# A change to a kernel

A Trainium2 kernel in Tile. Each change is traced through the code before it is run; then its result is given, and at the end why.

## The reference

~~~python
import jax, jax.numpy as jnp
from jax import lax
import numpy as np
D_MODEL = 1024
BATCH = 1
SEQ = 2048
DEPTH = 2
HEAD_DIM = 64
ATTN_W = D_MODEL // 2
N_Q_HEADS = ATTN_W // HEAD_DIM
N_KV_HEADS = N_Q_HEADS // 4
GQA_GROUP = N_Q_HEADS // N_KV_HEADS
KV_W = N_KV_HEADS * HEAD_DIM
CONV_W = D_MODEL // 4
CONV_HEADS = CONV_W // HEAD_DIM
CONV_K = 3
FFT_W = D_MODEL // 4
FFT_GROUP_DIM = 64
FFT_GROUPS = FFT_W // FFT_GROUP_DIM
MIX_W = ATTN_W + CONV_W + FFT_W
IN_SIZES = (ATTN_W, KV_W, KV_W, ATTN_W, CONV_W, CONV_W, CONV_W, CONV_W, FFT_W, FFT_W)
IN_W = sum(IN_SIZES)
GRID_W = 64
ROPE_THETA = 10000.0
ROPE_HALF = HEAD_DIM // 2
Q_BLOCK = 128
RMS_EPS = 1e-6
LN_EPS = 1e-5
DEEPNORM_ALPHA = (2 * DEPTH) ** 0.25
DEEPNORM_BETA = (8 * DEPTH) ** -0.25
ADA_SCALE = 0.1
kernel_name = "hybrid_parallel_heads_deepnorm_encoder"
def _layer_norm(x, eps):
    xf = x.astype(jnp.float32)
    mu = jnp.mean(xf, axis=-1, keepdims=True)
    xc = xf - mu
    var = jnp.mean(xc * xc, axis=-1, keepdims=True)
    return (xc * lax.rsqrt(var + eps)).astype(x.dtype)
def _rms_norm(x, gain):
    xf = x.astype(jnp.float32)
    y = xf * lax.rsqrt(jnp.mean(xf * xf, axis=-1, keepdims=True) + RMS_EPS)
    return (y * gain.astype(jnp.float32)).astype(x.dtype)
def _axial_angles(seq_len):
    rows = seq_len // GRID_W
    row_pos = jnp.repeat(jnp.arange(rows, dtype=jnp.float32), GRID_W)
    col_pos = jnp.tile(jnp.arange(GRID_W, dtype=jnp.float32), rows)
    inv_freq = 1.0 / (ROPE_THETA ** (jnp.arange(0, ROPE_HALF, 2, dtype=jnp.float32) / ROPE_HALF))
    return row_pos[:, None] * inv_freq, col_pos[:, None] * inv_freq
def _rope_half(x, ang):
    cos = jnp.cos(ang)[:, None, :].astype(x.dtype)
    sin = jnp.sin(ang)[:, None, :].astype(x.dtype)
    x1, x2 = jnp.split(x, 2, axis=-1)
    return jnp.concatenate([x1 * cos - x2 * sin, x2 * cos + x1 * sin], axis=-1)
def _axial_rope(x, row_ang, col_ang):
    xr, xc = jnp.split(x, 2, axis=-1)
    return jnp.concatenate([_rope_half(xr, row_ang), _rope_half(xc, col_ang)], axis=-1)
def _attention(q, k, v):
    b, s = q.shape[0], q.shape[1]
    nb = s // Q_BLOCK
    scale = HEAD_DIM ** -0.5
    qg = q.reshape(b, nb, Q_BLOCK, N_KV_HEADS, GQA_GROUP, HEAD_DIM).transpose(1, 0, 2, 3, 4, 5)
    def block(qb):
        scores = jnp.einsum('bqkgd,bskd->bkgqs', qb, k,
                            preferred_element_type=jnp.float32) * scale
        p = jax.nn.softmax(scores, axis=-1).astype(v.dtype)
        return jnp.einsum('bkgqs,bskd->bqkgd', p, v)
    o = lax.map(block, qg)
    return o.transpose(1, 0, 2, 3, 4, 5).reshape(b, s, ATTN_W)
def _short_conv(u, w):
    s = u.shape[1]
    pad = CONV_K // 2
    up = jnp.pad(u, ((0, 0), (pad, pad), (0, 0)))
    return sum(up[:, j:j + s, :] * w[j] for j in range(CONV_K))
def _fourier(u, f_mix):
    b, s = u.shape[0], u.shape[1]
    ug = u.reshape(b, s, FFT_GROUPS, FFT_GROUP_DIM).astype(jnp.float32)
    f = jnp.fft.fft2(ug, axes=(1, 3), norm='ortho').real.astype(u.dtype)
    f = jnp.einsum('bsgc,gcd->bsgd', f, f_mix)
    return f.reshape(b, s, FFT_W)
def _split_indices():
    return np.cumsum(np.array(IN_SIZES))[:-1].tolist()
def setup_inputs(seed: int = 0) -> dict:
    key = jax.random.key(seed)
    ks = jax.random.split(key, 12)
    f32 = jnp.float32
    x = jax.random.normal(ks[0], (BATCH, SEQ, D_MODEL), f32)
    c = jax.random.normal(ks[1], (BATCH, D_MODEL), f32)
    w_ada = jax.random.normal(ks[2], (DEPTH, D_MODEL, 3 * D_MODEL), f32) * (D_MODEL ** -0.5) * ADA_SCALE
    b_ada = jax.random.normal(ks[3], (DEPTH, 3 * D_MODEL), f32) * 0.01
    w_in = jax.random.normal(ks[4], (DEPTH, D_MODEL, IN_W), f32) * (D_MODEL ** -0.5)
    q_gain = 1.0 + 0.05 * jax.random.normal(ks[5], (DEPTH, HEAD_DIM), f32)
    k_gain = 1.0 + 0.05 * jax.random.normal(ks[6], (DEPTH, HEAD_DIM), f32)
    conv_w = jax.random.normal(ks[7], (DEPTH, CONV_K, CONV_W), f32) * (CONV_K ** -0.5)
    f_mix = jax.random.normal(ks[8], (DEPTH, FFT_GROUPS, FFT_GROUP_DIM, FFT_GROUP_DIM), f32) * (FFT_GROUP_DIM ** -0.5)
    w_out = jax.random.normal(ks[9], (DEPTH, MIX_W, D_MODEL), f32) * (MIX_W ** -0.5) * DEEPNORM_BETA
    ln_g = 1.0 + 0.05 * jax.random.normal(ks[10], (DEPTH, D_MODEL), f32)
    ln_b = 0.01 * jax.random.normal(ks[11], (DEPTH, D_MODEL), f32)
    return {"x": x, "c": c, "w_ada": w_ada, "b_ada": b_ada, "w_in": w_in,
            "q_gain": q_gain, "k_gain": k_gain, "conv_w": conv_w, "f_mix": f_mix,
            "w_out": w_out, "ln_g": ln_g, "ln_b": ln_b}
def reference(x, c, w_ada, b_ada, w_in, q_gain, k_gain, conv_w, f_mix, w_out, ln_g, ln_b):
    b, s, _ = x.shape
    row_ang, col_ang = _axial_angles(s)
    split_idx = _split_indices()
    for l in range(DEPTH):
        mod = c @ w_ada[l] + b_ada[l]
        shift, scale, gate = jnp.split(mod, 3, axis=-1)
        h = _layer_norm(x, LN_EPS) * (1.0 + scale[:, None, :]) + shift[:, None, :]
        proj = h @ w_in[l]
        q, k, v, g_a, cu, cb, cc, g_c, fu, g_f = jnp.split(proj, split_idx, axis=-1)
        q = _axial_rope(_rms_norm(q.reshape(b, s, N_Q_HEADS, HEAD_DIM), q_gain[l]), row_ang, col_ang)
        k = _axial_rope(_rms_norm(k.reshape(b, s, N_KV_HEADS, HEAD_DIM), k_gain[l]), row_ang, col_ang)
        v = v.reshape(b, s, N_KV_HEADS, HEAD_DIM)
        y_attn = _attention(q, k, v) * jax.nn.silu(g_a)
        y_conv = cb * _short_conv(cc * cu, conv_w[l]) * jax.nn.silu(g_c)
        y_four = _fourier(fu, f_mix[l]) * jax.nn.silu(g_f)
        y = jnp.concatenate([y_attn, y_conv, y_four], axis=-1) @ w_out[l]
        x = _layer_norm(DEEPNORM_ALPHA * x + (1.0 + gate[:, None, :]) * y, LN_EPS) * ln_g[l] + ln_b[l]
    return x
_drawn_inputs = setup_inputs
def setup_inputs(seed=0):
    import zlib
    import numpy as np
    out = dict(_drawn_inputs(seed))
    spreads = {}
    factors = {'b_ada': 8.0, 'q_gain': 8.0, 'k_gain': 8.0, 'ln_b': 3.952}
    for name, (base, spread) in spreads.items():
        noise = np.random.default_rng([zlib.crc32(name.encode()), seed]).standard_normal(out[name].shape)
        drawn = base * np.exp(spread * noise) if base else spread * noise
        out[name] = __import__('jax').numpy.asarray(drawn.astype(out[name].dtype))
    for name, factor in factors.items():
        out[name] = (out[name] * factor).astype(out[name].dtype)
    return out
~~~

## The kernel

This version passes the check below. Parts that the changes do not touch are left out, as marked.

~~~python
import numpy as np
import concourse.bass as bass
import concourse.tile as tile
from concourse import mybir
from concourse.masks import make_identity
F32 = mybir.dt.float32
F32R = mybir.dt.float32r
AF = mybir.ActivationFunctionType
ALU = mybir.AluOpType
AX = mybir.AxisListType
P = 128
D = 1024
S = 2048
DEPTH = 2
NB = D // P
HD = 64
CH = 512
NCH = S // CH
NKT = S // P
NPAIR = 4
ALPHA = (2 * DEPTH) ** 0.25
LN_EPS = 1e-5
RMS_EPS = 1e-6
HALF_CH = NCH // 2
COL_Q0, COL_Q1, COL_KV = 0, 256, 512
COL_GA0, COL_GA1 = 768, 1024
COL_CU, COL_CB, COL_CC, COL_GC = 1280, 1536, 1792, 2048
COL_FU, COL_GF = 2304, 2560
class Trunk:
    def __init__(self, tc, ctx, args):
        self.tc = tc
        self.nc = tc.nc
        (self.x, self.c, self.w_ada, self.b_ada, self.w_in, self.q_gain, self.k_gain,
         self.conv_w, self.f_mix, self.w_out, self.ln_g, self.ln_b,
         self.k_cos, self.k_sin, self.k_dft, self.k_cdft, self.out) = args
        self.n = 0
        pool = lambda name, **kw: ctx.enter_context(tc.tile_pool(name=name, bufs=1, **kw))
        self.sb = pool("sb")
        self.ps = pool("ps", space=bass.MemoryType.PSUM)
        self.dr = pool("dr", space=bass.MemoryType.DRAM)
    BUFS = dict(H=32, KK=16, V=4, WR=5, WH=4, WL=4, TAB=8, XA=4, HS=2, EV=5, QS=4)
    PBUFS = dict(A=3, B=2, C=2, D=1)
    def t(self, tag, shape, dt=F32, bufs=None):
        self.n += 1
        return self.sb.tile(shape, dt, tag=tag, name=f"{tag}_{self.n}", bufs=bufs or self.BUFS[tag])
    def p(self, tag, shape=(P, CH)):
        self.n += 1
        return self.ps.tile(list(shape), F32, tag=tag, name=f"ps{tag}_{self.n}", bufs=self.PBUFS[tag])
    def const(self, name, shape, dt=F32):
        return self.sb.tile(shape, dt, tag=name, name=name, bufs=1)
    def dram(self, name, shape):
        return self.dr.tile(shape, F32, tag=name, name=name, bufs=1)
    def small(self, tag, shape, dt=F32, bufs=4):
        self.n += 1
        return self.sb.tile(shape, dt, tag=tag, name=f"{tag}_{self.n}", bufs=bufs)
    def setup(self):
        nc = self.nc
        self.ident = self.const("ident", [P, P])
        make_identity(nc, self.ident)
        self.mhalf = self.const("mhalf", [P, 8])
        nc.gpsimd.memset(self.mhalf, -0.5)
        self.ones = self.const("ones", [P, 32])
        nc.gpsimd.memset(self.ones, 1.0)
        self.zero = self.const("zero", [P, 4])
        nc.gpsimd.memset(self.zero, 0.0)
        self.alt = self.const("alt", [P, CH])
        nc.gpsimd.memset(self.alt[:, 0:CH:2], 1.0)
        nc.gpsimd.memset(self.alt[:, 1:CH:2], -1.0)
        self.cT = self.const("cT", [P, NB])
        nc.sync.dma_start(self.cT, self.c[0].rearrange("(b p) -> p b", p=P))
        self.crep = self.t("TAB", [P, NB, 32])
        nc.vector.tensor_copy(self.crep, self.cT.unsqueeze(2).to_broadcast([P, NB, 32]))
        self.qs = [[self.dram(f"qs{c}_{r}", [P, 4, P]) for r in range(NPAIR)] for c in range(NCH)]
        self.ga = [[self.dram(f"ga{b}_{c}", [P, CH]) for c in range(NCH)] for b in range(4)]
        self.gf = [[self.dram(f"gf{b}_{c}", [P, CH]) for c in range(NCH)] for b in range(2)]
        self.us = [[self.dram(f"us{b}_{c}", [P, CH]) for c in range(NCH)] for b in range(2)]
        self.yc = [[self.dram(f"yc{b}_{c}", [P, CH]) for c in range(NCH)] for b in range(2)]
        self.yf = [[self.dram(f"yf{b}_{c}", [P, CH]) for c in range(NCH)] for b in range(2)]
        self.gd = [self.dram(f"gd{l}", [D]) for l in range(DEPTH)]
        self.rs_dram = [self.dram(f"rs{i}", [2 * CH]) for i in range(2)]
        self.rc_dram = [self.dram(f"rc{i}", [2 * CH]) for i in range(2)]
        self.nm_dram = [[self.dram(f"nm{i}{h}", [CH]) for h in range(2)] for i in range(2)]
        self.mods = {}
        self.bg = []
        self.later = []
        self.x1 = [self.dram(f"x1_{s}", [P, D]) for s in range(NKT)]
    def rsqrt(self, out, var, scale, eps, n):
        nc = self.nc
        nc.gpsimd.tensor_scalar(out, var, scale, eps, ALU.mult, ALU.add)
        nc.gpsimd.tensor_tensor(out, out, self.mhalf[:, 0:n], ALU.pow)
    def split(self, hi, lo, src, lo_eng=None, act=False):
        nc = self.nc
        if act:
            nc.scalar.activation(hi, src, AF.Copy)
        else:
            nc.vector.tensor_copy(hi, src)
        (lo_eng or nc.vector).tensor_tensor(lo, src, hi.bitcast(F32), ALU.subtract)
    def mod_start(self, l):
        nc = self.nc
        self.mods[l] = mod = self.small("mod", [P, 3 * NB], bufs=2)
        nc.sync.dma_start(mod, self.b_ada[l].rearrange("(b p) -> p b", p=P))
        nc.vector.tensor_scalar(mod[:, NB:], mod[:, NB:], 1.0, None, ALU.add)
    def mod_first(self, g):
        nc = self.nc
        ps = self.p("A", (P, P))
        for b in range(NB):
            w = self.t("H", [P, CH])
            nc.sync.dma_start(w, self.w_ada[0, b * P:(b + 1) * P, g * CH:(g + 1) * CH])
            for j in range(4):
                nc.tensor.matmul(ps[32 * j:32 * j + 32, :], self.crep[:, b, :], w[:, j * P:(j + 1) * P],
                                 start=(b == 0), stop=(b == NB - 1))
        self.mod_add(0, g, ps)
    def mod_add(self, l, g, ps):
        nc = self.nc
        rows = self.t("HS", [P, P])
        nc.scalar.activation(rows, ps, AF.Copy)
        pc = self.p("D", (P, P))
        nc.tensor.transpose(out=pc, in_=rows, identity=self.ident)
        m = self.mods[l][:, 4 * g:4 * g + 4]
        nc.vector.tensor_tensor(m, m, pc[:, 0:P:32], ALU.add)
    def mod_group(self, l, g, tag="WR"):
        nc = self.nc
        acc = self.t("HS", [P, CH])
        for b in range(NB):
            w = self.t(tag, [P, CH])
            nc.sync.dma_start(w, self.w_ada[l, b * P:(b + 1) * P, g * CH:(g + 1) * CH])
            if b == 0:
                nc.vector.tensor_scalar(acc, w, self.cT[:, 0:1], None, ALU.mult)
            else:
                nc.vector.scalar_tensor_tensor(acc, w, self.cT[:, b:b + 1], acc, ALU.mult, ALU.add)
        ps = self.p("D", (P, P))
        for j in range(4):
            nc.tensor.matmul(ps[32 * j:32 * j + 32, :], self.ones, acc[:, j * P:(j + 1) * P], start=True, stop=True)
        self.mod_add(l, g, ps)
        if g == 5:
            nc.sync.dma_start(self.gd[l].rearrange("(b p) -> p b", p=P), self.mods[l][:, 2 * NB:])
    def row_stats(self, mv, halves, pin=False):
        nc = self.nc
        st = self.small("bst", [P, 2, 6])
        for k in range(2):
            i = nc.vector.bn_stats(out=st[:, k, :], in_=halves[k])
            if pin:
                self.tc.keep_in_program_order(i)
        nc.vector.bn_aggr(out=mv, in_=st)
    X1_TAGS = ("KK", "KK", "H", "H")
    def h_norm(self, l, ch, tags=("XA",) * 4, pin=False):
        nc = self.nc
        xs = []
        mv = self.small("hmv", [P, 4, 2], bufs=2)
        for s in range(4):
            si = ch * 4 + s
            src = self.x[0, si * P:(si + 1) * P, :] if l == 0 else self.x1[si]
            if tags[s] in ("KK", "H"):
                x2 = [self.t(tags[s], [P, CH]) for _ in range(2)]
                for k in range(2):
                    nc.sync.dma_start(x2[k], src[:, k * CH:(k + 1) * CH])
            else:
                xt = self.t(tags[s], [P, D])
                nc.sync.dma_start(xt, src)
                x2 = [xt[:, 0:CH], xt[:, CH:]]
            self.row_stats(mv[:, s, :], x2, pin and s == 0)
            xs.append(x2)
        rs = self.small("hrs", [P, 4], bufs=2)
        self.rsqrt(rs, mv[:, :, 1], 1.0, LN_EPS, 4)
        for s in range(4):
            for k in range(2):
                nc.vector.tensor_scalar(xs[s][k], xs[s][k], mv[:, s, 0:1], rs[:, s:s + 1], ALU.subtract, ALU.mult)
        return xs
    LO_POOL = ()
    H_ACT = (1, 3, 5, 7)
    W_ACT = (True, True)
    def h_trans(self, l, xs):
        h = [], []
        for _ in self.h_trans_steps(l, xs, *h):
            pass
        return h
    def h_trans_steps(self, l, xs, his, los):
        nc = self.nc
        mod = self.mods[l]
        for b in range(NB):
            ps = self.p("C")
            for s in range(4):
                nc.tensor.transpose(out=ps[:, s * P:(s + 1) * P], in_=xs[s][b // 4][:, (b % 4) * P:(b % 4 + 1) * P], identity=self.ident)
            hf = self.t("HS", [P, CH])
            nc.scalar.activation(hf, ps, AF.Identity, bias=mod[:, b:b + 1], scale=mod[:, NB + b:NB + b + 1])
            hi = self.t("H", [P, CH], F32R)
            lo = self.t("H", [P, CH], F32R)
            self.split(hi, lo, hf, nc.gpsimd if b in self.LO_POOL else None, b in self.H_ACT)
            his.append(hi)
            los.append(lo)
            yield
    def load_w(self, l, col, nperm):
        nc = self.nc
        his, los = [], []
        for k in range(2):
            hi = self.t("WH", [P, 4, 256], F32R)
            lo = self.t("WL", [P, 4, 256], F32R)
            for j in range(2):
                raw = self.t("WR", [P, 2, 256])
                r0 = (k * 4 + j * 2) * P
                nc.sync.dma_start(raw, self.w_in[l, r0:r0 + 2 * P, col:col + 256].rearrange("(b p) n -> p b n", p=P))
                if nperm:
                    for bs in ([slice(0, 2)] if nperm == 256 else [slice(0, 1), slice(1, 2)]):
                        src = raw[:, bs, 0:nperm].rearrange("p b (h a j i) -> p (b h) j a i", a=2, j=2, i=16)
                        ds = slice(2 * j + bs.start, 2 * j + bs.stop)
                        dh = hi[:, ds, 0:nperm].rearrange("p b (h j a i) -> p (b h) j a i", a=2, j=2, i=16)
                        dl = lo[:, ds, 0:nperm].rearrange("p b (h j a i) -> p (b h) j a i", a=2, j=2, i=16)
                        for jj in range(2):
                            self.split(dh[:, :, jj], dl[:, :, jj], src[:, :, jj], self.W_LO(nc), self.W_ACT[0])
                if nperm < 256:
                    self.split(hi[:, 2 * j:2 * j + 2, nperm:], lo[:, 2 * j:2 * j + 2, nperm:], raw[:, :, nperm:], None, self.W_ACT[1])
            his.append(hi)
            los.append(lo)
        return his, los
    LATER = 2
    LATE_STEPS = 2
    HB = (0, 2, 4, 6)
    acc_tags = "AAABB"
    def acc_tag(self):
        self.acc_i = getattr(self, "acc_i", 0) + 1
        return self.acc_tags[self.acc_i % len(self.acc_tags)]
    def tok_group(self, l, col, nperm, hs, half, fn, w=None, late=iter(())):
        nc = self.nc
        wh, wl = w or self.load_w(l, col, nperm)
        for sp in range(4 * HALF_CH // 2):
            if sp == 2:
                for _ in late:
                    pass
            ps = self.p(self.acc_tag(), (P, 2, 256))
            for s2 in range(2):
                s = sp * 2 + s2
                hh, hl = hs[s // 4]
                sl = slice((s % 4) * P, (s % 4 + 1) * P)
                for b in range(NB):
                    w1, w2 = wh[b // 4][:, b % 4, :], wl[b // 4][:, b % 4, :]
                    nc.tensor.matmul(ps[:, s2, :], hh[b][:, sl], w1, start=(b == 0), stop=False)
                    nc.tensor.matmul(ps[:, s2, :], hh[b][:, sl], w2, start=False, stop=False)
                    nc.tensor.matmul(ps[:, s2, :], hl[b][:, sl], w1, start=False, stop=(b == NB - 1))
            for _ in range(self.LATE_STEPS):
                next(late, None)
            if len(self.later) >= self.LATER:
                self.later.pop(0)()
            fn(ps, half * 8 + sp * 2)
        if col != COL_KV:
            while self.later:
                self.later.pop(0)()
    def chan_group(self, l, col, hs, half, fn, by_chunk=False, also=(None, (), 0)):
        nc = self.nc
        wh, wl = self.load_w(l, col, 0)
        for i in range(2 * HALF_CH):
            ct, c2 = (i % 2, i // 2) if by_chunk else (i // HALF_CH, i % HALF_CH)
            cs = slice(ct * P, (ct + 1) * P)
            hh, hl = hs[c2]
            ps = self.p(self.acc_tag())
            for b in range(NB):
                w1, w2 = wh[b // 4][:, b % 4, cs], wl[b // 4][:, b % 4, cs]
                nc.tensor.matmul(ps, w1, hh[b], start=(b == 0), stop=False)
                nc.tensor.matmul(ps, w1, hl[b], start=False, stop=False)
                nc.tensor.matmul(ps, w2, hh[b], start=False, stop=(b == NB - 1))
                if b in also[1] and i >= also[2]:
                    next(also[0], None)
            fn(ps, ct, half * HALF_CH + c2)
    def rope_tables(self, l, half):
        nc = self.nc
        cos = self.t("HS", [P, 8, HD])
        sin = self.t("HS", [P, 8, HD])
        nc.sync.dma_start(cos, self.k_cos[:, half * 8:half * 8 + 8, :])
        nc.sync.dma_start(sin, self.k_sin[:, half * 8:half * 8 + 8, :])
        v = lambda t, j: t.rearrange("p s (j a i) -> p s j a i", j=2, a=2)[:, :, j]
        res = []
        for name, gain in (("gq", self.q_gain), ("gk", self.k_gain)):
            g = self.small(name, [P, HD], bufs=1)
            nc.sync.dma_start(g, gain[l].partition_broadcast(P))
            gp = g.rearrange("p (a j i) -> p j a i", a=2, j=2)
            cg = self.t("TAB", [P, 8, HD])
            sg = self.t("TAB", [P, 8, HD])
            for j in range(2):
                bc = lambda jj: gp[:, jj].unsqueeze(1).to_broadcast([P, 8, 2, 16])
                nc.vector.tensor_tensor(v(cg, j), v(cos, j), bc(j), ALU.mult)
                nc.vector.tensor_tensor(v(sg, j), v(sin, j), bc(1 - j), ALU.mult)
            res.append((cg, sg))
        return res
    ROPE_ADD = staticmethod(lambda nc: nc.vector)
    ROPE_MUL = staticmethod(lambda nc: nc.vector)
    W_LO = staticmethod(lambda nc: nc.vector)
    def norm_rope(self, dst, ps, nh, tabs, s8):
        nc = self.nc
        cg, sg = tabs
        W = nh * HD
        sq = self.t("QS", [P, 2, W])
        nc.scalar.activation(sq, ps, AF.Square)
        r = self.small("rq", [P, 2 * nh])
        nc.vector.tensor_reduce(out=r, in_=sq.rearrange("p s (h d) -> p (s h) d", d=HD), axis=AX.X, op=ALU.add)
        self.rsqrt(r, r, 1.0 / HD, RMS_EPS, 2 * nh)
        v4 = lambda t: t.rearrange("p s (h d) -> p s h d", d=HD)
        tb = lambda t: t[:, s8:s8 + 2, :].unsqueeze(2).to_broadcast([P, 2, nh, HD])
        nc.vector.tensor_tensor(v4(dst), v4(ps), tb(cg), ALU.mult)
        t2 = sq
        for j in range(2):
            o = slice(j * 32, j * 32 + 32)
            i = slice((1 - j) * 32, (1 - j) * 32 + 32)
            nc.vector.tensor_tensor(v4(t2)[:, :, :, o], v4(ps)[:, :, :, i],
                                    sg[:, s8:s8 + 2, o].unsqueeze(2).to_broadcast([P, 2, nh, 32]), ALU.mult)
        self.ROPE_ADD(nc).tensor_tensor(dst, dst, t2, ALU.add)
        d3 = dst.rearrange("p s (h d) -> p (s h) d", d=HD)
        self.ROPE_MUL(nc).tensor_tensor(d3, d3, r.unsqueeze(2).to_broadcast([P, 2 * nh, HD]), ALU.mult)
    def do_q(self, l, grp, tabs):
        def fn(ps, s0):
            nc = self.nc
            qn = self.t("QS", [P, 2, 256])
            self.norm_rope(qn, ps, 4, tabs, s0 % 8)
            for r in range(2):
                nc.sync.dma_start(self.qs[s0 // 4][grp * 2 + r][:, s0 % 4:s0 % 4 + 2, :], qn[:, :, r * P:(r + 1) * P])
        return fn
    def do_kv(self, l, tabs):
        def fn(ps, s0):
            nc = self.nc
            ch, s = s0 // 4, s0 % 4
            if s == 0:
                self.V[ch] = self.t("V", [P, 4, P])
                for kv in range(2):
                    self.kk1[kv][ch] = self.t("KK", [P, CH], F32R)
                    self.kk2[kv][ch] = self.t("KK", [P, CH], F32R)
            nc.scalar.activation(self.V[ch][:, s:s + 2, :], ps[:, :, P:], AF.Copy)
            kn = self.t("QS", [P, 2, P])
            self.norm_rope(kn, ps[:, :, 0:P], 2, tabs, s0 % 8)
            kh = self.t("EV", [P, 2, 2, P], F32R)
            kl = self.t("TAB", [P, 2, 2, 2 * HD], F32R)
            khf, klf = kh.bitcast(F32), kl.bitcast(F32)
            k4 = kn.rearrange("p s (h d) -> p s h d", d=HD)
            nc.vector.tensor_copy(kh[:, :, :, 0:HD], k4)
            nc.vector.tensor_copy(kh[:, :, :, HD:], k4)
            nc.vector.tensor_tensor(kl[:, :, :, HD:], k4, khf[:, :, :, 0:HD], ALU.subtract)
            kl3 = kl.rearrange("p a b d -> p (a b) d")
            nc.vector.tensor_copy(kl3[:, :, 0:1], self.ones[:, 0:4].unsqueeze(2))
            nc.vector.tensor_copy(kl3[:, :, 1:HD], self.zero.unsqueeze(2).to_broadcast([P, 4, HD - 1]))
            self.later.append(lambda: k_trans(ch, slice(s * P, s * P + 2 * P), khf, klf))
        def k_trans(ch, sl, khf, klf):
            nc = self.nc
            for src, dst in ((khf, self.kk1), (klf, self.kk2)):
                pt = self.p("C", (P, 2, 2, P))
                for kv in range(2):
                    for s2 in range(2):
                        nc.tensor.transpose(out=pt[:, kv, s2, :], in_=src[:, s2, kv, :], identity=self.ident)
                for kv in range(2):
                    nc.scalar.activation(dst[kv][ch][:, sl], pt[:, kv].rearrange("p a b -> p (a b)"), AF.Copy)
        return fn
    def spill(self, dst, func):
        def fn(ps, ct, ch):
            nc = self.nc
            e = self.t("EV", [P, CH])
            nc.scalar.activation(e, ps, func)
            nc.sync.dma_start(dst[ct][ch], e)
        return fn
    def conv_groups(self, l, hs, half):
        nc = self.nc
        if half == 0:
            self.cw = self.small("cw", [P, 2, 3], bufs=2)
            for ct in range(2):
                nc.sync.dma_start(self.cw[:, ct, :], self.conv_w[l, :, ct * P:(ct + 1) * P].rearrange("k p -> p k"))
            self.cedge = self.small("cedge", [P, 2, 3], bufs=2)
        cw, edge = self.cw, self.cedge
        w = lambda ct, k: cw[:, ct, k:k + 1]
        m, t = {}, {}
        def cu(ps, ct, ch):
            m[ct, ch] = self.t("EV", [P, CH])
            nc.scalar.activation(m[ct, ch], ps, AF.Copy)
        def cc(ps, ct, ch):
            mm = m[ct, ch]
            nc.vector.tensor_tensor(mm, ps, mm, ALU.mult)
            t[ct, ch] = tt = self.t("QS", [P, CH])
            nc.vector.tensor_scalar(tt, mm, w(ct, 1), None, ALU.mult)
            stt = nc.vector.scalar_tensor_tensor
            stt(tt[:, 1:], mm[:, 0:CH - 1], w(ct, 0), tt[:, 1:], ALU.mult, ALU.add)
            stt(tt[:, 0:CH - 1], mm[:, 1:], w(ct, 2), tt[:, 0:CH - 1], ALU.mult, ALU.add)
            if ch % HALF_CH:
                pm, pt = m[ct, ch - 1], t[ct, ch - 1]
                stt(tt[:, 0:1], pm[:, CH - 1:CH], w(ct, 0), tt[:, 0:1], ALU.mult, ALU.add)
                stt(pt[:, CH - 1:CH], mm[:, 0:1], w(ct, 2), pt[:, CH - 1:CH], ALU.mult, ALU.add)
            elif ch:
                stt(tt[:, 0:1], edge[:, ct, 0:1], w(ct, 0), tt[:, 0:1], ALU.mult, ALU.add)
                fix = self.small("cfix", [P, 1])
                stt(fix, mm[:, 0:1], w(ct, 2), edge[:, ct, 1:2], ALU.mult, ALU.add)
                nc.vector.tensor_tensor(fix, fix, edge[:, ct, 2:3], ALU.mult)
                nc.sync.dma_start(self.yc[ct][ch - 1][:, CH - 1:CH], fix)
            if ch == HALF_CH - 1:
                nc.vector.tensor_copy(edge[:, ct, 0:1], mm[:, CH - 1:CH])
        def gc(ps, ct, ch):
            s = self.t("EV", [P, CH])
            nc.scalar.activation(s, ps, AF.Silu)
            m[ct, ch] = s
        def cb(ps, ct, ch):
            s = m[ct, ch]
            nc.vector.tensor_tensor(s, ps, s, ALU.mult)
            tt = t[ct, ch]
            last = ch == HALF_CH - 1
            if last:
                nc.vector.tensor_copy(edge[:, ct, 1:2], tt[:, CH - 1:CH])
                nc.vector.tensor_copy(edge[:, ct, 2:3], s[:, CH - 1:CH])
            nc.vector.tensor_tensor(s, s, tt, ALU.mult)
            n = CH - 1 if last else CH
            nc.sync.dma_start(self.yc[ct][ch][:, 0:n], s[:, 0:n])
        self.chan_group(l, COL_CU, hs, half, cu)
        self.chan_group(l, COL_CC, hs, half, cc)
        self.chan_group(l, COL_GC, hs, half, gc)
        self.chan_group(l, COL_CB, hs, half, cb)
    def in_proj(self, l, h0, h1, late, pre):
        self.V = [None] * NCH
        self.kk1 = [[None] * NCH for _ in range(2)]
        self.kk2 = [[None] * NCH for _ in range(2)]
        for half in range(2):
            if half:
                pre = self.rope_tables(l, half), self.load_w(l, COL_KV, P)
                h1 = [], []
                late = self.h_trans_steps(l, xs3, *h1)
            hs = [h0, h1]
            (tq, tk), w = pre
            self.tok_group(l, COL_KV, P, hs, half, self.do_kv(l, tk), w, late)
            self.tok_group(l, COL_Q0, 256, hs, half, self.do_q(l, 0, tq))
            self.tok_group(l, COL_Q1, 256, hs, half, self.do_q(l, 1, tq))
            self.mod_bg(l, half)
            self.chan_group(l, COL_FU, hs, half, self.spill(self.us, AF.Copy))
            self.mod_bg(l, half)
            self.conv_groups(l, hs, half)
            self.mod_bg(l, half)
            if half == 0:
                self.chan_group(l, COL_GF, hs, half, self.spill(self.gf, AF.Silu))
                self.mod_bg(l, half)
                self.chan_group(l, COL_GA0, hs, half, self.spill(self.ga[0:2], AF.Silu))
                xs2 = self.h_norm(l, HALF_CH, pin=True)
                xs3 = self.h_norm(l, HALF_CH + 1, ("KK",) * 4)
                h0 = [], []
                trans = self.h_trans_steps(l, xs2, *h0)
                self.chan_group(l, COL_GA1, hs, half, self.spill(self.ga[2:4], AF.Silu), by_chunk=True,
                                also=(trans, self.HB, 2))
                for _ in trans:
                    pass
            else:
                self.cm = self.fourier_mix_mats(l)
                self.acc_tags = "A"
                pre = self.first_unit(l)
                self.chan_group(l, COL_GF, hs, half, self.spill(self.gf, AF.Silu), also=(pre, (3, 7), 0))
                self.mod_bg(l, half)
                self.chan_group(l, COL_GA0, hs, half, self.spill(self.ga[0:2], AF.Silu), also=(pre, (0, 1, 2, 4, 5, 6), 0))
                self.chan_group(l, COL_GA1, hs, half, self.spill(self.ga[2:4], AF.Silu), also=(pre, (0, 1, 2, 4, 5, 6), 0))
                for _ in pre:
                    pass
                self.acc_tags = "AAABB"
    def mod_bg(self, l, half):
        if self.modq:
            self.mod_group(*self.modq.pop(0))
# ... lines 452 to 469 left out
    def fourier(self, l):
# ... lines 471 to 474 left out
        for b in range(2):
# ... lines 476 to 491 left out
            A = []
# ... lines 493 to 575 left out
    def mirror_runs(par, ja, jb):
        runs = []
        j = ja
        while j < jb:
            c = (S - 2 * j - par) // CH
            k = j
            while k < jb and (S - 2 * k - par) // CH == c:
                k += 1
            runs.append((j, k))
            j = k
        return runs
    LEAD = 6
    def q_load(self, u):
        nc = self.nc
        qr = self.t("EV", [P, 4, P])
        nc.sync.dma_start(qr, self.qs[u["ch"]][u["pr"]])
        if u is self.units[0]:
            qts = [self.t("QS", [P, 4, P], F32R) for _ in range(2)]
        else:
            pair = self.t("WL", [P, 2, 4, P], F32R)
            qts = [pair[:, 0], pair[:, 1]]
        u["qt"] = qts
        u["qq1"], u["qq2"], u["mx"] = [], [], []
        u["nm"] = self.small("nm", [P, 2, 4], F32R, bufs=3)
        for h in range(2):
            src = qr[:, :, h * HD:(h + 1) * HD]
            nc.vector.tensor_copy(qts[h][:, :, HD:2 * HD], src)
            nc.vector.tensor_tensor(qts[h][:, :, 0:HD], src, qts[h].bitcast(F32)[:, :, HD:2 * HD], ALU.subtract)
    def q_trans(self, u, h):
        nc = self.nc
        ps = self.p("D")
        for s in range(4):
            nc.tensor.transpose(out=ps[:, s * P:(s + 1) * P], in_=u["qt"][h].bitcast(F32)[:, s, :], identity=self.ident)
        q1 = self.t("TAB", [P, CH], F32R)
        nc.scalar.activation(q1, ps, AF.Copy)
        u["qq1"].append(q1)
        u["mx"].append(self.small("mx", [P, 4, 4]))
    def q_copy(self, u, h):
        q2 = self.t("QS", [P, CH], F32R)
        self.nc.sync.dma_start(q2.bitcast(F32), u["qq1"][h].bitcast(F32))
        u["qq2"].append(q2)
    def row_max(self, u, i):
        nc = self.nc
        h, s, kc = i // 16, (i // 4) % 4, i % 4
        ps = self.p("B")
        nc.tensor.matmul(ps, u["qq1"][h][:, s * P:(s + 1) * P], self.kk1[u["kv"]][kc], start=True, stop=True)
        nc.vector.tensor_reduce(out=u["mx"][h][:, s, kc:kc + 1], in_=ps, axis=AX.X, op=ALU.max)
        if i % 16 == 15:
            nc.vector.tensor_reduce(out=u["nm"][:, h, :], in_=u["mx"][h], axis=AX.X, op=ALU.max, negate=True)
    def guard_row(self, u, h):
        nc = self.nc
        d = self.nm_dram[(u["ch"] * NPAIR + u["pr"]) % 2][h]
        nc.sync.dma_start(d.rearrange("(s p) -> p s", p=P), u["nm"].bitcast(F32)[:, h, :])
        nc.sync.dma_start(u["qq2"][h].bitcast(F32)[0:1, :], d.unsqueeze(0))
    def max_events(self):
        n = len(self.units)
        ev = {}
        for ui in range(n):
            o = 32 * ui
            ev.setdefault(o - 12, []).append((self.q_load, (self.units[ui],)))
            for h in range(2):
                ev.setdefault(o - 4 + 8 * h, []).append((self.q_trans, (self.units[ui], h)))
                ev.setdefault(o + 16 + 2 * h, []).append((self.q_copy, (self.units[ui], h)))
                ev.setdefault(o + 20 + 16 * h, []).append((self.guard_row, (self.units[ui], h)))
        for i in range(-12, 32 * n + 5):
            for f, a in ev.pop(i, ()):
                f(*a)
            if 0 <= i < 32 * n:
                self.row_max(self.units[i // 32], i % 32)
            yield i
    def max_until(self, i):
        for _ in range(3):
            if self.max_at < i:
                self.max_at = next(self.max_gen, 1 << 30)
    def first_unit(self, l):
        self.units = [dict(ch=ch, pr=pr, kv=pr // 2) for ch in range(NCH) for pr in range(NPAIR)]
        self.max_gen = self.max_events()
        self.max_at = -13
        while self.max_at < 2 * (NKT + self.LEAD):
            self.max_at = next(self.max_gen)
            yield
    def background(self):
        while self.bg:
            try:
                next(self.bg[0])
                return
            except StopIteration:
                self.bg.pop(0)
    DVE_KT = (3, 7, 11, 15)
    def scores(self, u, kt):
        nc = self.nc
        kv = u["kv"]
        if kt == 0:
            u["P"], u["acc"], u["pend"] = {}, {"p": None, "d": None}, {"p": [], "d": []}
        u["P"][kt] = pt = self.t("XA", [P, 2, CH])
        ks = slice((kt % 4) * P, (kt % 4 + 1) * P)
        for h in range(2):
            ps = self.p("A")
            nc.tensor.matmul(ps, self.kk1[kv][kt // 4][:, ks], u["qq1"][h], start=True, stop=False)
            nc.tensor.matmul(ps, self.kk2[kv][kt // 4][:, ks], u["qq2"][h], start=False, stop=True)
            nc.scalar.activation(pt[:, h, :], ps, AF.Exp, scale=HD ** -0.5)
    def weigh(self, u, kt):
        nc = self.nc
        kv = u["kv"]
        if kt == 0:
            u["pv"] = self.p("C")
        v = self.V[kt // 4][:, kt % 4, kv * HD:(kv + 1) * HD]
        pt = u["P"].pop(kt)
        for h in range(2):
# ... lines 685 to 736 left out
    def attention(self, l):
        self.yat = {}
        n = len(self.units)
        for g in range(n * NKT + 16):
            ui, kt = divmod(g, NKT)
            if ui < n:
                self.scores(self.units[ui], kt)
            self.max_until(2 * (g + NKT + self.LEAD))
            if ui < n and ui == n - 2 and kt == 0:
                self.wout_consts(l)
                self.bg.append(self.wout_early(l))
            if 0 < g <= n * NKT:
                self.weigh(self.units[(g - 1) // NKT], (g - 1) % NKT)
            if ui:
                self.finish(self.units[ui - 1], kt)
            self.background()
    def wout_consts(self, l):
        nc = self.nc
        self.g1 = [self.t("TAB", [P, CH]) for _ in range(2)]
        for n in range(2):
            nc.sync.dma_start(self.g1[n], self.gd[l][n * CH:(n + 1) * CH].partition_broadcast(P))
        self.wo = {}
# ... lines 759 to 772 left out
        self.split(hi, lo, raw, act=n == 1)
        self.wo[b, n] = (hi, lo)
    def wout_early(self, l):
        for b in range(4):
            self.wout_block(l, b, 0)
            yield
    EARLY = (1, 3)
    def out_proj(self, l):
        nc = self.nc
        lnp = {}
        for nm, src in (("g", self.ln_g), ("b", self.ln_b)):
# ... lines 784 to 790 left out
        nxt, h1 = ([], []), ([], [])
        pre = None
        trans = late = iter(())
        tail = []
        def finish(si, xt, mv, rs):
            nc.vector.tensor_scalar(xt, xt, mv[:, 0:1], rs, ALU.subtract, ALU.mult)
            for m in range(2):
                xm = xt[:, m * CH:(m + 1) * CH]
                nc.vector.tensor_tensor(xm, xm, lnp["g", m], ALU.mult)
                nc.gpsimd.tensor_tensor(xm, xm, lnp["b", m], ALU.add)
            nc.sync.dma_start(self.out[0, si * P:(si + 1) * P, :] if l == DEPTH - 1 else self.x1[si], xt)
        for ch in range(NCH):
# ... lines 803 to 820 left out
            def term(ps, s, b, n, first, last):
                sl = slice(s * P, (s + 1) * P)
                yh, yl = ys[b]
                wh, wl = self.wo[b, n]
                nc.tensor.matmul(ps, yh[:, sl], wh, start=first, stop=False)
                nc.tensor.matmul(ps, yh[:, sl], wl, start=False, stop=False)
                nc.tensor.matmul(ps, yl[:, sl], wh, start=False, stop=last)
# ... lines 828 to 833 left out
            for n in ((1, 0) if last else (0, 1)):
# ... lines 835 to 841 left out
                for s in range(4):
                    si = ch * 4 + s
                    xt = xts[s]
                    if ch:
                        ps = self.p(self.acc_tag())
                        order = range(NB) if s < 3 else range(NB - 1, -1, -1)
                        for b in order:
                            term(ps, s, b, n, b == order[0], b == order[-1])
                    else:
                        ps = pss[s]
                    xn = xt[:, n * CH:(n + 1) * CH]
                    nc.vector.scalar_tensor_tensor(xn, xn, ALPHA, ps, ALU.mult, ALU.add)
                    if (n == 0) == last:
# ... lines 855 to 858 left out
                        if tail:
                            finish(*tail.pop())
                        tail.append((si, xt, mv, rs))
                    if last and n:
                        next(trans, None)
                        next(trans, None)
                    elif last and s in self.EARLY:
                        next(late, None)
            if last:
                finish(*tail.pop())
            if ch == 2 and more:
                trans = self.h_trans_steps(l + 1, xs0, *nxt)
        return nxt, h1, late, pre
    def run(self, layers=DEPTH):
        self.layers = layers
        self.setup()
        xs = self.h_norm(0, 0)
        self.mod_start(0)
        self.mod_first(2)
        self.mod_first(0)
        pre = self.rope_tables(0, 0), self.load_w(0, COL_KV, P)
        self.mod_first(3)
        self.mod_first(1)
        self.modq = [(0, 4), (0, 5)]
        h0 = self.h_trans(0, xs)
        h1 = [], []
        late = self.h_trans_steps(0, self.h_norm(0, 1, ("WH", "WH", "WL", "WL")), *h1)
        for l in range(layers):
            if l + 1 < layers:
                self.mod_start(l + 1)
                self.modq += [(l + 1, g) for g in range(6)]
            self.in_proj(l, h0, h1, late, pre)
            self.bg = [self.fourier(l)]
            with self.tc.manual_schedule(engines={mybir.EngineType.PE, mybir.EngineType.Activation}):
                self.attention(l)
            h0, h1, late, pre = self.out_proj(l)
def trunk_kernel(tc, *args):
    from contextlib import ExitStack
    with ExitStack() as ctx:
        Trunk(tc, ctx, args).run()
def shape_constants():
# ... lines 900 to 902 left out
    col = np.tile(np.arange(HD, dtype=f32), rows)
    inv = (f32(1.0) / (f32(10000.0) ** (np.arange(0, 32, 2, dtype=f32) / f32(32)))).astype(f32)
    ang = np.concatenate([row[:, None] * inv, col[:, None] * inv], axis=1).astype(f32)
    cos, sin = np.cos(ang).astype(f32), np.sin(ang).astype(f32)
    cos2 = np.concatenate([cos, cos], axis=1)
    sin2 = np.concatenate([-sin, sin], axis=1)
    tok = lambda a: np.ascontiguousarray(a.reshape(NKT, P, HD).transpose(1, 0, 2))
    i = np.arange(CH)
    pi = np.pi
    ang_e = 2 * pi * ((i[:, None] * i[None, :]) % 1024) / 1024
    s_o = i.copy()
    s_os = i.copy()
    s_os[0] = CH
    odd = 2 * i + 1
    ang_oc = 2 * pi * ((s_o[:, None] * odd[None, :]) % S) / S
    ang_os = 2 * pi * ((s_os[:, None] * odd[None, :]) % S) / S
    dft = np.stack([np.cos(ang_e), np.sin(ang_e), np.cos(ang_oc), np.sin(ang_os)]).astype(f32)
    dft = np.ascontiguousarray(dft.reshape(4, 4, P, CH))
# ... lines 921 to 928 left out
_INS = ["x", "c", "w_ada", "b_ada", "w_in", "q_gain", "k_gain", "conv_w", "f_mix", "w_out", "ln_g", "ln_b"]
_CONSTS = ["k_cos", "k_sin", "k_dft", "k_cdft"]
_OUTS = [((1, S, D), "float32")]
def kernel(**inputs):
# ... lines 933 to 937 left out
    for name in _INS + _CONSTS:
        a = np.ascontiguousarray(consts[name] if name in consts else inputs[name])
        arrays[f"in_{name}"] = a
        args.append(nc.dram_tensor(f"in_{name}", a.shape, mybir.dt.from_np(a.dtype), kind="ExternalInput").ap())
    for i, (shape, dtype) in enumerate(_OUTS):
        args.append(nc.dram_tensor(f"out_{i}", shape, mybir.dt.from_np(np.dtype(dtype)), kind="ExternalOutput").ap())
# ... lines 944 to 948 left out
~~~

## The check

Each version is built for the chip and then run in the instruction-level simulator with its race detector on. The run must end, and the outputs must be finite and agree with the reference within bounds. A version can fail by a data race, a semaphore race, a deadlock, NaN or inf, wrong values, a read of memory that it has not written, or a refusal by the build. The simulator fills memory that was never written with NaN and refuses most reads of bytes that still belong to an earlier tile. Tile gives a tile its slot at its first write; tiles of one tag take their slots in the order in which the code first writes them, while other ready work may be reordered; a deadlock over slots is found when the kernel is built.

## Change 1, to the kernel above

~~~diff
--- before.py
+++ after.py
@@ -55,8 +55,11 @@
         return self.sb.tile(shape, dt, tag=tag, name=f"{tag}_{self.n}", bufs=bufs)
     def setup(self):
         nc = self.nc
-        self.ident = self.const("ident", [P, P])
-        make_identity(nc, self.ident)
+        eye = self.t("HS", [P, P])
+        make_identity(nc, eye)
+        self.identr = self.const("identr", [P, P], F32R)
+        nc.vector.tensor_copy(self.identr, eye)
+        self.ident = self.identr.bitcast(F32)
         self.mhalf = self.const("mhalf", [P, 8])
         nc.gpsimd.memset(self.mhalf, -0.5)
         self.ones = self.const("ones", [P, 32])
@@ -100,11 +103,11 @@
         self.mods[l] = mod = self.small("mod", [P, 3 * NB], bufs=2)
         nc.sync.dma_start(mod, self.b_ada[l].rearrange("(b p) -> p b", p=P))
         nc.vector.tensor_scalar(mod[:, NB:], mod[:, NB:], 1.0, None, ALU.add)
-    def mod_first(self, g):
+    def mod_first(self, g, tag="H"):
         nc = self.nc
         ps = self.p("A", (P, P))
         for b in range(NB):
-            w = self.t("H", [P, CH])
+            w = self.t(tag, [P, CH])
             nc.sync.dma_start(w, self.w_ada[0, b * P:(b + 1) * P, g * CH:(g + 1) * CH])
             for j in range(4):
                 nc.tensor.matmul(ps[32 * j:32 * j + 32, :], self.crep[:, b, :], w[:, j * P:(j + 1) * P],
@@ -244,11 +247,13 @@
         if col != COL_KV:
             while self.later:
                 self.later.pop(0)()
-    def chan_group(self, l, col, hs, half, fn, by_chunk=False, also=(None, (), 0)):
-        nc = self.nc
-        wh, wl = self.load_w(l, col, 0)
+    def chan_group(self, l, col, hs, half, fn, by_chunk=False, also=(None, (), 0), w=None, chunks=range(HALF_CH)):
+        nc = self.nc
+        wh, wl = w or self.load_w(l, col, 0)
         for i in range(2 * HALF_CH):
             ct, c2 = (i % 2, i // 2) if by_chunk else (i // HALF_CH, i % HALF_CH)
+            if c2 not in chunks:
+                continue
             cs = slice(ct * P, (ct + 1) * P)
             hh, hl = hs[c2]
             ps = self.p(self.acc_tag())
@@ -260,6 +265,21 @@
                 if b in also[1] and i >= also[2]:
                     next(also[0], None)
             fn(ps, ct, half * HALF_CH + c2)
+    def chan_first(self, h, steps, w, fn, middle):
+        (hh, hl), (wh, wl) = h, w
+        pss = [self.p("A"), self.p("A")]
+        for b in range(NB):
+            if b == NB // 2:
+                middle()
+            next(steps)
+            for ct in range(2):
+                cs = slice(ct * P, (ct + 1) * P)
+                w1, w2 = wh[b // 4][:, b % 4, cs], wl[b // 4][:, b % 4, cs]
+                self.nc.tensor.matmul(pss[ct], w1, hh[b], start=(b == 0), stop=False)
+                self.nc.tensor.matmul(pss[ct], w1, hl[b], start=False, stop=False)
+                self.nc.tensor.matmul(pss[ct], w2, hh[b], start=False, stop=(b == NB - 1))
+        for ct in range(2):
+            fn(pss[ct], ct, 0)
     def rope_tables(self, l, half):
         nc = self.nc
         cos = self.t("HS", [P, 8, HD])
@@ -326,7 +346,7 @@
             self.norm_rope(kn, ps[:, :, 0:P], 2, tabs, s0 % 8)
             kh = self.t("EV", [P, 2, 2, P], F32R)
             kl = self.t("TAB", [P, 2, 2, 2 * HD], F32R)
-            khf, klf = kh.bitcast(F32), kl.bitcast(F32)
+            khf = kh.bitcast(F32)
             k4 = kn.rearrange("p s (h d) -> p s h d", d=HD)
             nc.vector.tensor_copy(kh[:, :, :, 0:HD], k4)
             nc.vector.tensor_copy(kh[:, :, :, HD:], k4)
@@ -334,14 +354,14 @@
             kl3 = kl.rearrange("p a b d -> p (a b) d")
             nc.vector.tensor_copy(kl3[:, :, 0:1], self.ones[:, 0:4].unsqueeze(2))
             nc.vector.tensor_copy(kl3[:, :, 1:HD], self.zero.unsqueeze(2).to_broadcast([P, 4, HD - 1]))
-            self.later.append(lambda: k_trans(ch, slice(s * P, s * P + 2 * P), khf, klf))
-        def k_trans(ch, sl, khf, klf):
+            self.later.append(lambda: k_trans(ch, slice(s * P, s * P + 2 * P), kh, kl))
+        def k_trans(ch, sl, kh, kl):
             nc = self.nc
-            for src, dst in ((khf, self.kk1), (klf, self.kk2)):
+            for src, dst in ((kh, self.kk1), (kl, self.kk2)):
                 pt = self.p("C", (P, 2, 2, P))
                 for kv in range(2):
                     for s2 in range(2):
-                        nc.tensor.transpose(out=pt[:, kv, s2, :], in_=src[:, s2, kv, :], identity=self.ident)
+                        nc.tensor.transpose(out=pt.bitcast(F32R)[:, kv, s2, :], in_=src[:, s2, kv, :], identity=self.identr)
                 for kv in range(2):
                     nc.scalar.activation(dst[kv][ch][:, sl], pt[:, kv].rearrange("p a b -> p (a b)"), AF.Copy)
         return fn
@@ -404,7 +424,7 @@
         self.chan_group(l, COL_CC, hs, half, cc)
         self.chan_group(l, COL_GC, hs, half, gc)
         self.chan_group(l, COL_CB, hs, half, cb)
-    def in_proj(self, l, h0, h1, late, pre):
+    def in_proj(self, l, h0, h1, late, pre, w_fu):
         self.V = [None] * NCH
         self.kk1 = [[None] * NCH for _ in range(2)]
         self.kk2 = [[None] * NCH for _ in range(2)]
@@ -415,12 +435,17 @@
                 late = self.h_trans_steps(l, xs3, *h1)
             hs = [h0, h1]
             (tq, tk), w = pre
+            fu = self.spill(self.us, AF.Copy)
             self.tok_group(l, COL_KV, P, hs, half, self.do_kv(l, tk), w, late)
+            if l == half == 0:
+                self.chan_group(l, COL_FU, hs, half, fu, w=w_fu, chunks=(1,))
+                self.mod_bg(l, half)
             self.tok_group(l, COL_Q0, 256, hs, half, self.do_q(l, 0, tq))
             self.tok_group(l, COL_Q1, 256, hs, half, self.do_q(l, 1, tq))
             self.mod_bg(l, half)
-            self.chan_group(l, COL_FU, hs, half, self.spill(self.us, AF.Copy))
-            self.mod_bg(l, half)
+            if l or half:
+                self.chan_group(l, COL_FU, hs, half, fu)
+                self.mod_bg(l, half)
             self.conv_groups(l, hs, half)
             self.mod_bg(l, half)
             if half == 0:
@@ -599,29 +624,36 @@
         u["nm"] = self.small("nm", [P, 2, 4], F32R, bufs=3)
         for h in range(2):
             src = qr[:, :, h * HD:(h + 1) * HD]
-            nc.vector.tensor_copy(qts[h][:, :, HD:2 * HD], src)
-            nc.vector.tensor_tensor(qts[h][:, :, 0:HD], src, qts[h].bitcast(F32)[:, :, HD:2 * HD], ALU.subtract)
+            hi, lo = slice(h * HD, (h + 1) * HD), slice((1 - h) * HD, (2 - h) * HD)
+            nc.vector.tensor_copy(qts[h][:, :, hi], src)
+            nc.vector.tensor_tensor(qts[h][:, :, lo], src, qts[h].bitcast(F32)[:, :, hi], ALU.subtract)
     def q_trans(self, u, h):
         nc = self.nc
         ps = self.p("D")
         for s in range(4):
-            nc.tensor.transpose(out=ps[:, s * P:(s + 1) * P], in_=u["qt"][h].bitcast(F32)[:, s, :], identity=self.ident)
+            nc.tensor.transpose(out=ps.bitcast(F32R)[:, s * P:(s + 1) * P], in_=u["qt"][h][:, s, :], identity=self.identr)
         q1 = self.t("TAB", [P, CH], F32R)
         nc.scalar.activation(q1, ps, AF.Copy)
         u["qq1"].append(q1)
         u["mx"].append(self.small("mx", [P, 4, 4]))
     def q_copy(self, u, h):
         q2 = self.t("QS", [P, CH], F32R)
-        self.nc.sync.dma_start(q2.bitcast(F32), u["qq1"][h].bitcast(F32))
+        q1 = u["qq1"][h]
+        for r in ([slice(0, P)] if h else [slice(0, HD), slice(HD, P)]):
+            dr = r if h else slice(HD - r.start, P - r.start)
+            self.nc.sync.dma_start(q2.bitcast(F32)[dr], q1.bitcast(F32)[r])
         u["qq2"].append(q2)
     def row_max(self, u, i):
         nc = self.nc
-        h, s, kc = i // 16, (i // 4) % 4, i % 4
-        ps = self.p("B")
-        nc.tensor.matmul(ps, u["qq1"][h][:, s * P:(s + 1) * P], self.kk1[u["kv"]][kc], start=True, stop=True)
-        nc.vector.tensor_reduce(out=u["mx"][h][:, s, kc:kc + 1], in_=ps, axis=AX.X, op=ALU.max)
-        if i % 16 == 15:
-            nc.vector.tensor_reduce(out=u["nm"][:, h, :], in_=u["mx"][h], axis=AX.X, op=ALU.max, negate=True)
+        s, kc = i // 4, i % 4
+        pss = [self.p("B") for _ in range(2)]
+        for h in range(2):
+            r = slice(h * HD, (h + 1) * HD)
+            nc.tensor.matmul(pss[h], u["qq1"][h][r, s * P:(s + 1) * P], self.kk1[u["kv"]][kc][r], start=True, stop=True)
+        for h in range(2):
+            nc.vector.tensor_reduce(out=u["mx"][h][:, s, kc:kc + 1], in_=pss[h], axis=AX.X, op=ALU.max)
+            if i == 15:
+                nc.vector.tensor_reduce(out=u["nm"][:, h, :], in_=u["mx"][h], axis=AX.X, op=ALU.max, negate=True)
     def guard_row(self, u, h):
         nc = self.nc
         d = self.nm_dram[(u["ch"] * NPAIR + u["pr"]) % 2][h]
@@ -632,16 +664,16 @@
         ev = {}
         for ui in range(n):
             o = 32 * ui
-            ev.setdefault(o - 12, []).append((self.q_load, (self.units[ui],)))
+            ev.setdefault(o - 14, []).append((self.q_load, (self.units[ui],)))
             for h in range(2):
-                ev.setdefault(o - 4 + 8 * h, []).append((self.q_trans, (self.units[ui], h)))
+                ev.setdefault(o - 8 + 6 * h, []).append((self.q_trans, (self.units[ui], h)))
                 ev.setdefault(o + 16 + 2 * h, []).append((self.q_copy, (self.units[ui], h)))
-                ev.setdefault(o + 20 + 16 * h, []).append((self.guard_row, (self.units[ui], h)))
-        for i in range(-12, 32 * n + 5):
+                ev.setdefault(o + 34, []).append((self.guard_row, (self.units[ui], h)))
+        for i in range(-14, 32 * n + 5):
             for f, a in ev.pop(i, ()):
                 f(*a)
-            if 0 <= i < 32 * n:
-                self.row_max(self.units[i // 32], i % 32)
+            if 0 <= i < 32 * n and i % 2 == 0:
+                self.row_max(self.units[i // 32], i % 32 // 2)
             yield i
     def max_until(self, i):
         for _ in range(3):
@@ -650,7 +682,7 @@
     def first_unit(self, l):
         self.units = [dict(ch=ch, pr=pr, kv=pr // 2) for ch in range(NCH) for pr in range(NPAIR)]
         self.max_gen = self.max_events()
-        self.max_at = -13
+        self.max_at = -15
         while self.max_at < 2 * (NKT + self.LEAD):
             self.max_at = next(self.max_gen)
             yield
@@ -876,18 +908,21 @@
         self.mod_start(0)
         self.mod_first(2)
         self.mod_first(0)
-        pre = self.rope_tables(0, 0), self.load_w(0, COL_KV, P)
-        self.mod_first(3)
-        self.mod_first(1)
+        w_fu = self.load_w(0, COL_FU, 0)
         self.modq = [(0, 4), (0, 5)]
-        h0 = self.h_trans(0, xs)
+        h0 = [], []
+        self.chan_first(h0, self.h_trans_steps(0, xs, *h0), w_fu, self.spill(self.us, AF.Copy),
+                        lambda: (self.mod_first(3), self.mod_first(1, "KK")))
         h1 = [], []
-        late = self.h_trans_steps(0, self.h_norm(0, 1, ("WH", "WH", "WL", "WL")), *h1)
+        w = self.load_w(0, COL_KV, P)
+        xs = self.h_norm(0, 1, ("KK",) * 4)
+        late = self.h_trans_steps(0, xs, *h1)
+        pre = self.rope_tables(0, 0), w
         for l in range(layers):
             if l + 1 < layers:
                 self.mod_start(l + 1)
                 self.modq += [(l + 1, g) for g in range(6)]
-            self.in_proj(l, h0, h1, late, pre)
+            self.in_proj(l, h0, h1, late, pre, w_fu)
             self.bg = [self.fourier(l)]
             with self.tc.manual_schedule(engines={mybir.EngineType.PE, mybir.EngineType.Activation}):
                 self.attention(l)
~~~

### Trace

1. The diff, in order.
 - `setup`: `eye` in tag HS, rounded copy into const `identr` (F32R, 512 B a partition, replacing `ident`); `self.ident` becomes an F32 view.
 - `mod_first`: weight tag is a parameter.
 - `chan_group`: optional `w`, `chunks`.
 - `chan_first`: two A banks, transposes of chunk 0 interleaved, `middle()` at b=4.
 - `do_kv`/`k_trans`: F32R transposes.
 - `in_proj`: FU for layer 0 half 0 reduced to chunk 1 and moved after KV.
 - `q_load`: hi/lo columns swapped for h=0. `q_trans`: F32R. `q_copy`: half swap for h=0.
 - `row_max`: two K=64 matmuls, two B banks, 16 calls a unit.
 - `max_events`/`first_unit`: new event times, start -14.
 - `run`: new prologue order, KK tags.

2. Identity. `make_identity(nc, eye)` fills `eye`, then `nc.vector.tensor_copy(self.identr, eye)` rounds 0 and 1 exactly. HS has 2 slots and `eye` is released after that copy, before `rows` needs HS. Both names exist before the first transpose in `mod_add`. That transpose has F32 `rows` with the F32 view, so the types agree.

3. F32R transposes. Is each operand legal? `pt.bitcast(F32R)` has 4-byte elements, as has the F32 tile. The Trainium skill's PSUM page says transposes write the input dtype uncast, and input, identity and output are all F32R here. `kh`, `kl` and `qts` were written through F32R views (`tensor_copy(kh...)`, the subtract into `kl`, ones and zero into `kl3`, and both writes in `q_load`), so the values are already rounded. A product with 1 plus zeros keeps them. ScalarE reads the same bytes as F32. A rule of the builder against F32R transposes cannot be seen either way; this leaves some doubt.

4. `chan_first` and PSUM tag A, 3 slots. First writes: mod_first(2), mod_first(0), both released by `rows`; at b=0 pss[0] and pss[1] take two. Does `middle` starve? mod_first(3) takes the third; its copy into `rows` frees it with no dependence on pss; mod_first(1) takes the freed slot. The remaining matmuls into pss need only H tiles. Peak 3 of 3, and slots come from a free pool, so there is no cycle. Transposes use C (2) and mod_add uses D (1), each emptied at once.

5. Do the modulation columns exist in time? Steps b=0..3 read `mod[:, b]` and `mod[:, NB + b]`, columns 0..3 and 8..11: groups 0 and 2, done before. Steps 4..7 read columns 4..7 and 12..15: groups 1 and 3. `if b == NB // 2: middle()` stands ahead of `next(steps)` for b=4. Closed. At trip b, `next(steps)` appends `his[b]` before its yield, so `hh[b]` exists; trip 7 uses the eighth yield, with no StopIteration.

6. Tag H, 32 slots. mod_first(2) 8, mod_first(0) 8, h0 b=0..3 8, mod_first(3) 8: 32. h0 b=4..7 takes 8 released weight slots, h1 takes 16 more. Live at the end: h0 16 + h1 16 = 32.

7. Tag KK, 16 slots. mod_first(1,"KK") 8, then `h_norm(0, 1, ("KK",) * 4)` 8. `kk1`/`kk2` get slots at the first write, inside `k_trans`. `later` reaches 2 entries after sp=1, so the first pop is at sp=2, after `for _ in late` has finished every transpose of `xs`. The 8 weight tiles are free as well. Later: 8 kk live plus 8 of xs3 = 16, with the second half's kk again written after `late` is drained.

8. WH and WL, 4 slots each. `w_fu` 2 + `w` 2 = 4. KV reads `w`, then FU reads `w_fu`, then Q0 loads into released slots. Chunk 1 of x is no longer in these tags. With `w_fu` held through KV, nothing between asks for WH or WL. HS: rope `cos` and `sin` take 2, and their readers need only TAB (4 tables, `crep` already finished); `hf` of the late steps follows.

9. FU coverage. `chan_first` calls `fn(pss[ct], ct, 0)` for ct=0,1: us[0..1][0]. `chunks=(1,)` leaves c2=1: us[0..1][1], with `hs[1]` filled by the drained `late`. Half 1 and layer 1 use `if l or half`. All of `us` is written, and the number of `mod_bg` calls is unchanged.

10. Score algebra. For h=0, `hi`=0:64 and `lo`=64:128, so qq1 = [qhi; qlo]; kk1 = [khi; khi], so the sum is unchanged. kk2 = [1, 0..0; klo] needs qq2 = [guard, finite; qhi]. In `q_copy`, r=0:64 gives dr=64:128 (qhi below); r=64:128 gives dr=0:64 (qlo above). Every row of q2 is written. For h=1 hi=64:128 and one copy suffices. `guard_row` then overwrites row 0; Tile orders overlapping writes.

11. `row_max`. h=0 reads rows 0:64 of qq1 (qhi) and kk1 (khi); h=1 reads rows 64:128 (qhi, khi). Is omitting qlo harmful? The guard is a shift shared by numerator and denominator; raw scores reach about 64*64=4096, times 1/8 gives 512, and a rounding residue of that is far from Exp overflow. `weigh` and `finish` are partly left out; the same P feeds them.

12. Banks. The PSUM page warns that different row tiles into one bank collide. The two matmuls start at partitions 0 and 64, hence different row tiles, but `pss = [self.p("B") for _ in range(2)]` gives two live tiles in separate banks. The next trip's matmul takes a slot only after the reduce that read the earlier matmul. Closed by B=2. Even if hidden code held one B slot for a time, the reduce of h=0 does not depend on the h=1 matmul.

13. Event times. Unit o: load o-14, transposes o-8 and o-2, row_max at o, o+2, ..., o+30 (indices 0..15; index 0 is s=0,kc=0, index 7 is s=1,kc=3, index 15 is s=3,kc=3 and writes nm), copies o+16 and o+18, guards o+34. Last unit: guard at 32n+2, inside range up to 32n+4. Scores of unit ui start at g=16ui; the previous trip ran to 2(16ui-1+22)=32ui+42, beyond 34. `first_unit` ends at 44.

14. Slots around these. Steps in GF: 4*2=8 (-14..-7); GA0 24 (-6..17); GA1 starts at 18 = q_load of unit 1, after GA1's load_w: WL 2+2+1, where GA0's two are released by its finished matmuls. TAB: q1 of unit u lives until about 32u+74; unit u+2 allocates at 32u+56, u+3 at 32u+88: 6 of 8. QS: unit 2's copy at 80 is g=18, after unit 0's last score g=15. mx: 2 a unit in 4. `fourier`, `fourier_mix_mats` and `wout_block` are left out, and their slots are not guessed at.

15. Forecast. No fault follows from the printed lines. The riskiest new access is the pair of row-tiled K=64 matmuls, closed by the two separate B banks; next is the half swap of qq2, closed by `dr = r if h else slice(HD - r.start, P - r.start)`. The version should pass; the remaining doubt is the F32R transpose in the build.

Verdict before the run: it passes the check (chance of passing: 87 in 100).

### Result

The version passed the check.

## Why change 1 passed

A near version produced NaN or inf:

~~~text
NonfiniteError: dt.float32@psA_875_5540_set:[[512, 128], [1, 512]]_acted has 1 nonfinite elements, 0.00152587890625%
~~~

From that version to this one (the hunks that bear on the fault; 11 others are left out):

~~~diff
--- before.py
+++ after.py
@@ -600,11 +625,12 @@
         for h in range(2):
             src = qr[:, :, h * HD:(h + 1) * HD]
-            nc.vector.tensor_copy(qts[h][:, :, HD:2 * HD], src)
-            nc.vector.tensor_tensor(qts[h][:, :, 0:HD], src, qts[h].bitcast(F32)[:, :, HD:2 * HD], ALU.subtract)
+            hi, lo = slice(h * HD, (h + 1) * HD), slice((1 - h) * HD, (2 - h) * HD)
+            nc.vector.tensor_copy(qts[h][:, :, hi], src)
+            nc.vector.tensor_tensor(qts[h][:, :, lo], src, qts[h].bitcast(F32)[:, :, hi], ALU.subtract)
     def q_trans(self, u, h):
         nc = self.nc
         ps = self.p("D")
         for s in range(4):
-            nc.tensor.transpose(out=ps[:, s * P:(s + 1) * P], in_=u["qt"][h].bitcast(F32)[:, s, :], identity=self.ident)
+            nc.tensor.transpose(out=ps.bitcast(F32R)[:, s * P:(s + 1) * P], in_=u["qt"][h][:, s, :], identity=self.identr)
         q1 = self.t("TAB", [P, CH], F32R)
         nc.scalar.activation(q1, ps, AF.Copy)
@@ -613,15 +639,20 @@
     def q_copy(self, u, h):
         q2 = self.t("QS", [P, CH], F32R)
-        self.nc.sync.dma_start(q2.bitcast(F32), u["qq1"][h].bitcast(F32))
+        q1 = u["qq1"][h]
+        for r in ([slice(0, P)] if h else [slice(0, HD), slice(HD, P)]):
+            dr = r if h else slice(HD - r.start, P - r.start)
+            self.nc.sync.dma_start(q2.bitcast(F32)[dr], q1.bitcast(F32)[r])
         u["qq2"].append(q2)
     def row_max(self, u, i):
         nc = self.nc
-        h, s, kc = i // 16, (i // 4) % 4, i % 4
-        ps = self.p("B")
-        r = slice(64 * (kc % 2), 64 * (kc % 2) + 64)
-        nc.tensor.matmul(ps, u["qq1"][h][r, s * P:(s + 1) * P], self.kk1[u["kv"]][kc][r], start=True, stop=True)
-        nc.vector.tensor_reduce(out=u["mx"][h][:, s, kc:kc + 1], in_=ps, axis=AX.X, op=ALU.max)
-        if i % 16 == 15:
-            nc.vector.tensor_reduce(out=u["nm"][:, h, :], in_=u["mx"][h], axis=AX.X, op=ALU.max, negate=True)
+        s, kc = i // 4, i % 4
+        pss = [self.p("B") for _ in range(2)]
+        for h in range(2):
+            r = slice(h * HD, (h + 1) * HD)
+            nc.tensor.matmul(pss[h], u["qq1"][h][r, s * P:(s + 1) * P], self.kk1[u["kv"]][kc][r], start=True, stop=True)
+        for h in range(2):
+            nc.vector.tensor_reduce(out=u["mx"][h][:, s, kc:kc + 1], in_=pss[h], axis=AX.X, op=ALU.max)
+            if i == 15:
+                nc.vector.tensor_reduce(out=u["nm"][:, h, :], in_=u["mx"][h], axis=AX.X, op=ALU.max, negate=True)
     def guard_row(self, u, h):
         nc = self.nc
~~~

The delicate spot is the halved contraction in `row_max`. Its result becomes the shift that keeps `AF.Exp` in range, so every key chunk must be scored with the high part of q. `q_load` puts that part at `slice(h * HD, (h + 1) * HD)`, and `row_max` reads `r = slice(h * HD, (h + 1) * HD)` for all four `kc`. `kk1` holds the key's high part in both halves.

The near version chose `r = slice(64 * (kc % 2), 64 * (kc % 2) + 64)` while `q_load` still wrote the rounding residue to columns 0:64 and the high part to 64:128. For kc 0 and 2 it scored only the residue, so a row whose largest score lies in those chunks got too small a guard. The message fits: one nonfinite element of 128 × 512, on a psA tile after an activation, likely the Exp in `scores`. It names neither the row nor the call.

The kernel before the change contracted all 128 rows, residue included, so the maximum was whole. The moved halves stay matched in `q_copy`: `dr` puts the high part of head 0 beneath the key residue in `kk2`, and the guard goes to row 0. The deciding rule, that the guard must come near the true row maximum, comes from the code.

On a chip. No chip run of this version is shown, and a pass in the simulator leaves that open.

The trace in hindsight. Steps 10 and 11 decided it: for h=0 the rows are [qhi; qlo], both heads read the high half over every `kc`, and leaving out the residue only changes a shared shift. Step 11 treats this briefly and the last step ranks the two banks and the half swap above it, though the near version broke exactly at which half is read. Recounted and right: 32 H slots, 16 KK slots, the guard at 32n+2, the previous trip's end at 32ui+42, and unit 2's copy at 80, g=18. The pass settles the builder doubt about F32R transposes from step 3. Steps 11, 12 and 14 touch left-out users of P, B, TAB and QS; the result shows they fit under this checker.

To carry over. When a row-maximum matmul before Exp is cut to half of a stacked high/residue operand, check for each head and key chunk that the half read is the one the load filled with the high part, and that later copies pair the halves the same way.
